# A change to a kernel

A Trainium2 kernel in raw Bass. Each change is traced through the code before it is run; then its result is given, and at the end why.

## The inputs

From the reference program:

~~~python
D_MODEL = 1024
BATCH = 1
SEQ = 128
DEPTH = 2
DEC_BATCH = 1
DEC_SEQ = 512
PAST_LEN = 256
GRID_W = 64
HEAD_DIM = 64
W_A = D_MODEL // 4
W_B = D_MODEL // 2
W_C = D_MODEL - W_A - W_B
H_A = W_A // HEAD_DIM
HD_A = HEAD_DIM
RWKV_DECAY_LORA = 64
RWKV_ICLR_LORA = 64
RWKV_GATE_LORA = 128
DECAY_SCALE = 0.606531
H_B = W_B // HEAD_DIM
DV = HEAD_DIM
DK = HEAD_DIM // 2
ROPE_PAIRS = DK // 4
ROPE_BASE = 10000.0
Q_BLOCK = 128
LRU_BW = HEAD_DIM
LRU_BLOCKS = W_C // LRU_BW
CONV_W = 4
CONV_LEFT = 2
LRU_C = 8.0
PEER_HEADS = 8
PEER_N_KEYS = 128
PEER_TOPK = 16
PEER_DQ = 256
N_EXPERTS = PEER_N_KEYS ** 2
PEER_BLOCK = 128
D_IN = 3 * W_A + 3 * W_B + 2 * W_C
SPLIT_POINTS = (W_A, 2 * W_A, 3 * W_A, 3 * W_A + W_B, 3 * W_A + 2 * W_B, 3 * W_A + 3 * W_B, 3 * W_A + 3 * W_B + W_C)
RMS_EPS = 1e-6
GN_EPS = 64e-5
kernel_name = 'hybrid_diffusion_rwkv7_diffattn_rglru_peer_step'
~~~

The reference program's inputs, by name, type and shape:

~~~text
x_prompt: float32 [1, 128, 1024]
x_sample: float32 [1, 512, 1024]
c: float32 [1, 1024]
cache_k: float32 [1, 2, 8, 256, 64]
cache_v: float32 [1, 2, 8, 256, 64]
state_rwkv: float32 [1, 2, 2, 4, 64, 64]
state_lru: float32 [1, 2, 2, 256]
c_ctx: float32 [1024]
mod_w: float32 [2, 1024, 6144]
mod_b: float32 [2, 6144]
norm1_g: float32 [2, 1024]
norm2_g: float32 [2, 1024]
w_in: float32 [2, 1024, 2816]
w_out: float32 [2, 1024, 1024]
rwkv_w0: float32 [2, 2, 256]
rwkv_wA: float32 [2, 2, 1024, 64]
rwkv_wB: float32 [2, 2, 64, 256]
rwkv_a0: float32 [2, 2, 256]
rwkv_aA: float32 [2, 2, 1024, 64]
rwkv_aB: float32 [2, 2, 64, 256]
rwkv_gA: float32 [2, 1024, 128]
rwkv_gB: float32 [2, 128, 256]
rwkv_kk: float32 [2, 256]
rwkv_ka: float32 [2, 256]
rwkv_rk: float32 [2, 4, 64]
rwkv_ln_g: float32 [2, 256]
diff_lq1: float32 [2, 32]
diff_lk1: float32 [2, 32]
diff_lq2: float32 [2, 32]
diff_lk2: float32 [2, 32]
diff_subln_g: float32 [2, 64]
lru_conv_w: float32 [2, 4, 256]
lru_conv_b: float32 [2, 256]
lru_wa: float32 [2, 2, 4, 64, 64]
lru_ba: float32 [2, 2, 256]
lru_wx: float32 [2, 2, 4, 64, 64]
lru_bx: float32 [2, 2, 256]
lru_lambda: float32 [2, 2, 256]
peer_wq: float32 [2, 1024, 2048]
peer_keys: float32 [2, 8, 2, 128, 128]
peer_u: float32 [2, 16384, 1024]
peer_v: float32 [2, 16384, 1024]
final_norm_g: float32 [1024]
~~~

## The kernel

This version passes the check below. Parts that the changes do not touch are left out, as marked.

~~~python
from contextlib import ExitStack
import numpy as np
import concourse.bass as bass
from concourse import mybir
F32 = mybir.dt.float32
U32 = mybir.dt.uint32
F32R = mybir.dt.float32r
ALU = mybir.AluOpType
ACT = mybir.ActivationFunctionType
AX = mybir.AxisListType
P = 128
D = 1024
DEPTH = 2
NS = 512
NPR = 128
NT = NS + NPR
TILES = NT // P
PAST = 256
# ... lines 19 to 23 left out
HB = 8
CB = 4
DK = 32
# ... lines 27 to 94 left out
def load_stage(g, l):
# ... lines 96 to 103 left out
    with nc.Block() as block:
# ... lines 105 to 127 left out
        def _(act):
# ... lines 129 to 132 left out
            nc.scalar.activation(g.tiny[:, 2:4], g.tiny[:, 0:2], ACT.Exp).then_inc(ex, 1)
            nc.scalar.activation(g.nsp2[:, :], v("lam"), ACT.Exp, scale=-1.0).then_inc(silu, 1)
            act.wait_ge(silu, 2)
            c.did(nc.scalar.activation(g.nsp[:, :], g.nsp2[:, :], ACT.Ln, bias=1.0))
def gemm_plain(g, name, weights, n_out, R, rhs, take, n=NT, wring=None, extra=None):
# ... lines 138 to 140 left out
    with ExitStack() as st, nc.Block() as block:
# ... lines 142 to 167 left out
        def _(ve):
            ve.sem_inc(taken, R)
            with ve.Fori(0, n_out // R) as i:
                for j in range(R):
                    ve.wait_ge(ready, i * R + (j + 1))
                    take(ve, i * R + j, g.flat[:, 1024 * j:1024 * j + n]).then_inc(taken, 1)
# ... lines 174 to 185 left out
def gemm(g, name, weights, n_out, R, SR, rhs, take):
# ... lines 187 to 189 left out
    with ExitStack() as st, nc.Block() as block:
# ... lines 191 to 201 left out
        def _(act):
            act.sem_inc(ready, SR)
            with act.Fori(0, n_out // R) as i:
                for j in range(R):
                    act.wait_ge(w_in[j], i * 16 + 16)
                    act.wait_ge(ready, i * R + (j + 1))
                    nc.scalar.activation(hi[:, j % SR, :, :], raw[:, j, :, :], ACT.Copy).then_inc(w_hi, 1)
# ... lines 209 to 238 left out
def mod_stage(g, l):
# ... lines 240 to 243 left out
    with nc.Block() as block:
        @block.vector
        def _(ve):
# ... lines 247 to 249 left out
            for i, (name, part) in enumerate((("n1", 1), ("n2", 4))):
                c.then(ve.tensor_scalar(g.gain[:, i, :, :], g.modT[:, part * KC:(part + 1) * KC, :], 1.0, None, ALU.add))
                c.then(ve.tensor_tensor(g.gain[:, i, :, :], g.gain[:, i, :, :],
                                        v(name).unsqueeze(2).broadcast_to([P, KC, 2]), ALU.mult))
def norm_stage(g, name, out, gain, shift, low=None):
# ... lines 255 to 257 left out
    with ExitStack() as st, nc.Block() as block:
# ... lines 259 to 263 left out
        def _(act):
# ... lines 265 to 270 left out
            for kc in range(KC):
# ... lines 272 to 276 left out
                if low is not None:
                    act.wait_ge(normed, 2 * kc + 1)
                    nc.scalar.activation(out[:, kc, :], raw(kc), ACT.Copy).then_inc(normed, 1)
# ... lines 280 to 287 left out
        def _(ve):
            c = Counter(ve, steps)
            ve.wait_ge(sum_ready, KC)
            c.did(ve.tensor_scalar(rs[:, 0, :], g.flat[:, 0:NT], 1.0 / D, RMS_EPS, ALU.mult, ALU.add))
# ... lines 292 to 304 left out
def split_stage(g, name, src, hi, lo):
    nc = g.nc
    high = g.sem(f"{name}_high")
    with nc.Block() as block:
        @block.scalar
        def _(act):
            for kc in range(KC):
                nc.scalar.activation(hi[:, kc, :], src[:, kc, :], ACT.Copy).then_inc(high, 1)
# ... lines 313 to 318 left out
def proj_stage(g, l):
# ... lines 320 to 324 left out
    with ExitStack() as st, nc.Block() as block:
# ... lines 326 to 335 left out
        def _(act):
            for c in range(NP):
# ... lines 338 to 340 left out
                nc.scalar.activation(hi[:, c % 2, :, :], raw[:, :, :], ACT.Copy).then_inc(w_hi, 1)
# ... lines 342 to 412 left out
        for bank, (a, b) in enumerate(((0, NS), (NS, NT))):
            mm = pe.matmul(g.ps[:, first_bank + 2 * c + bank, 0:b - a], g.bones, src(c)[:, a:b], start=True, stop=True)
        mm.then_inc(done, 1)
def subln_stage(g):
    nc = g.nc
    sq, sums, steps, roots = (g.sem(f"subln_{x}") for x in ("squared", "summed", "steps", "roots"))
    with ExitStack() as st, nc.Block() as block:
# ... lines 420 to 431 left out
        def _(ve):
            k = Counter(ve, steps)
            for c in range(CB):
                ve.wait_ge(sums, c + 1)
                k.did(ve.tensor_scalar(s[:, c, :], g.flat[:, 1024 * c:1024 * c + NT], 1.0 / HD, SUB_EPS, ALU.mult, ALU.add))
# ... lines 437 to 441 left out
def lru_stage(g, l):
# ... lines 443 to 446 left out
    with ExitStack() as st, nc.Block() as block:
# ... lines 448 to 485 left out
        def _(act):
# ... lines 487 to 490 left out
            for c in range(CC):
                for dr in range(2):
# ... lines 493 to 496 left out
                    for q, dst, bias in ((0, ga, "ba"), (1, gi, "bx")):
                        act.wait_ge(gate_mm, n + 1)
                        nc.scalar.activation(dst[:, :], g.flat[:, 1024 * (n % 4):1024 * (n % 4) + NT], ACT.Sigmoid,
# ... lines 500 to 502 left out
                    s.did(nc.scalar.activation(a[:, :], ga[:, :], ACT.Exp, scale=g.nsp[:, col:col + 1]))
# ... lines 504 to 553 left out
def rwkv_prepare(g, l, keep):
# ... lines 555 to 559 left out
    with ExitStack() as st, nc.Block() as block:
# ... lines 561 to 588 left out
                    rows = slice(dr * HD, (dr + 1) * HD)
                    for c in range(CA):
                        sums(wb[rows, q, c * P:(c + 1) * P], t1[rows, 0, :] if q == 0 else g.proj[rows, LA, :])
            for c in range(CA):
                sums(gb[:, c * P:(c + 1) * P], t1[:, 1, :])
            for c in range(CA):
                pe.wait_ge(sq, c + 1)
                sums(g.bones, e[:, c, 0, :])
        @block.scalar
        def _(act):
            nc.scalar.activation(t1[:, 0, :], g.proj[:, LW, :], ACT.Tanh).then_inc(first, 1)
            nc.scalar.activation(t1[:, 1, :], g.proj[:, LG, :], ACT.Sigmoid).then_inc(first, 1)
            n = 0
            for q, dst, bias in ((0, lw, "w0"), (1, aa, "a0")):
                for i in range(4):
                    act.wait_ge(zs, n + 1)
                    nc.scalar.activation(dst[:, i, :], g.flat[:, 1024 * (n % 4):1024 * (n % 4) + NT], ACT.Sigmoid,
                                         bias=v(bias, i, i + 1)).then_inc(z_tk, 1)
                    n += 1
            for c in range(CA):
                act.wait_ge(zs, n + 1)
                nc.scalar.activation(gt[:, c, :], g.flat[:, 1024 * (n % 4):1024 * (n % 4) + NT], ACT.Copy).then_inc(z_tk, 1)
                n += 1
            for c in range(CA):
                act.wait_ge(kk_tk, c + 1)
                nc.scalar.activation(e[:, c, 0, :], e[:, c, 1, :], ACT.Sqrt).then_inc(roots, 1)
            for i in range(4):
                act.wait_ge(logs, 2 * i + 2)
                nc.scalar.activation(e[:, i % 2, 2, :], e[:, i % 2, 0, :], ACT.Exp, scale=-1.0).then_inc(exps, 1)
                act.wait_ge(exps, 3 * i + 1)
                nc.scalar.activation(e[:, i % 2, 0, :], e[:, i % 2, 0, :], ACT.Exp).then_inc(exps, 1)
                nc.scalar.activation(e[:, i % 2, 1, :], e[:, i % 2, 1, :], ACT.Exp).then_inc(exps, 1)
        @block.vector
        def _(ve):
            k = Counter(ve, kks)
            ve.wait_ge(loaded, 48)
            for c in range(CA):
                k.then(ve.tensor_scalar(kk[:, c, :], g.proj[:, K0 + c, :], v("kk", c, c + 1), None, ALU.mult))
                ve.tensor_tensor(e[:, c, 0, :], kk[:, c, :], kk[:, c, :], ALU.mult).then_inc(sq, 1)
            for c in range(CA):
                n = 10 + c
                ve.wait_ge(zs, n + 1)
                ve.tensor_scalar(e[:, c, 1, :], g.flat[:, 1024 * (n % 4):1024 * (n % 4) + NT], 1e-12, None, ALU.max).then_inc(kk_tk, 1)
            for c in range(CA):
                ve.wait_ge(roots, c + 1)
                k.then(ve.reciprocal(e[:, c, 1, :], e[:, c, 0, :]))
                k.then(ve.tensor_tensor(kk[:, c, :], kk[:, c, :], e[:, c, 1, :], ALU.mult))
            k.then(ve.tensor_scalar(lw[:, :, :], lw[:, :, :], -DECAY_SCALE, None, ALU.mult))
            def log_sums(i):
                dr = i // 2
                o, m, x = e[:, i % 2, 0, :], sc[:, dr, :], lw[:, i, :]
                if dr:
                    o, m, x = o[:, ::-1], m[:, ::-1], x[:, ::-1]
                if i >= 2:
                    ve.wait_ge(kks, k.n)
                ve.tensor_tensor_scan(o, m, x, 0.0, ALU.mult, ALU.add).then_inc(logs, 1)
                ve.wait_ge(logs, 2 * i + 1)
                ve.tensor_tensor(e[:, i % 2, 1, :], e[:, i % 2, 0, :], lw[:, i, :], ALU.subtract).then_inc(logs, 1)
            def tiled(x):
                return x.rearrange("p (t n) -> p t n", n=P)
            log_sums(0)
            for i in range(4):
                dr, c = divmod(i, 2)
                if i < 3:
                    log_sums(i + 1)
                ve.wait_ge(exps, 3 * i + 3)
                ep, em, en = (e[:, i % 2, j, :] for j in range(3))
                k.did(ve.tensor_tensor(ar[:, dr, c, :, 1, :], tiled(g.proj[:, R0 + c, :]), tiled(ep), ALU.mult))
                k.did(ve.scalar_tensor_tensor(ar[:, dr, c, :, 0, :], tiled(kk[:, c, :]), -1.0, tiled(em), ALU.mult, ALU.mult))
                k.did(ve.tensor_copy(pc[:, dr, c, :], ep.rearrange("p (n t) -> p n t", t=CH)[:, :, 0 if dr else CH - 1]))
                b, kh = g.proj[:, BH0 + i, :], g.proj[:, KH0 + i, :]
                k.then(ve.tensor_tensor(b, kk[:, c, :], aa[:, i, :], ALU.mult))
                k.did(ve.tensor_tensor(b, b, en, ALU.mult))
                k.then(ve.tensor_scalar(kh, aa[:, i, :], v("ka", c, c + 1), g.omka[:, c:c + 1], ALU.mult, ALU.add))
                k.then(ve.tensor_tensor(kh, kh, g.proj[:, K0 + c, :], ALU.mult))
                k.then(ve.tensor_tensor(kh, kh, en, ALU.mult))
HOPS = [("pairs", "V"), ("lower", "VA"), ("square1", "VA"), ("square2", "VA"), ("square3", "VA"), ("square4", "VA"),
        ("square5", "V"), ("inverse", "V")] + [(x + str(i), "V") for i in range(2) for x in ("rhs", "sa", "state")]
SLOTS = [(step, dr, name, by) for step in range(TILES) for dr in range(2) for name, by in HOPS]
UNITS = [(h, t) for t in range(TILES) for h in range(HB)]
# ... lines 669 to 676 stand in the diff
    ar, gt, pc = keep
    ready, byv, bya = g.sem("products_ready"), g.sem("by_vector"), g.sem("by_scalar")
    loaded, zeroed, stored, own, final = (g.sem(f"scan_{x}") for x in ("loaded", "zeroed", "stored", "steps", "final_states"))
    scale = DK ** -0.5
# ... lines 681 to 687 stand in the diff
        mb = g.sb(st, "mb", [P, CA, 2, 2, P])
        mk = g.sb(st, "mk", [P, CA, 2, 2, P])
        pw = g.sb(st, "pw", [P, HA, P])
        pwt = g.sb(st, "pwt", [P, HA, P])
        x = g.sb(st, "x", [P, HA, P])
        bt = g.sb(st, "bt", [P, 2, CA * P])
        sz = g.sb(st, "sz", [P, 2, CA, P])
        szt = g.sb(st, "szt", [P, CA, P])
        rh = g.sb(st, "rh", [P, CA * P])
        sa = g.sb(st, "sa", [P, CA * P])
        p = g.sb(st, "p", [P, 2, 2, NS + PAST])
        pt = g.sb(st, "pt", [P, 2, NS + PAST])
        mx = g.sb(st, "mx", [P, 2, 4])
        sm = g.sb(st, "sm", [P, 2, 4])
        heads = [(c, h, slice(h * HD, (h + 1) * HD)) for c in range(CA) for h in range(2)]
        def tile(step, dr):
            return TILES - 1 if step == TILES - 1 else (step if dr == 0 else NS // P - 1 - step)
        def half(i, dr):
            return i if dr == 0 else 1 - i
        def nk(t):
            return P if t == TILES - 1 else NS + PAST
        @block.sync
        def _(sync):
            sync.dma_start(mask[:, :, :], d["consts"][:, CI["maskF"][0]:CI["maskF"][0] + 4 * P]).then_inc(loaded, 16)
            sync.dma_start(low[:, :, :], d["consts"][:, CI["lowF"][0]:CI["lowF"][0] + 2 * P]).then_inc(loaded, 16)
            sync.wait_ge(zeroed, 1)
            for h in range(2):
                rows = slice(h * HD, (h + 1) * HD)
                sync.dma_start(sz[rows, :, :, h * HD:(h + 1) * HD], d["state_rwkv"][l, h]).then_inc(loaded, 16)
            sync.wait_ge(final, 4)
            for h in range(2):
                rows = slice(h * HD, (h + 1) * HD)
                sync.dma_start(d["new_rwkv"][l, h], sz[rows, :, :, h * HD:(h + 1) * HD]).then_inc(stored, 16)
            sync.wait_ge(stored, 32)
        @block.tensor
        def _(pe):
            def hop(name, dr, t):
                bh = lambda c: g.proj[:, BH0 + 2 * dr + c, t * P:(t + 1) * P]
                kh = lambda c: g.proj[:, KH0 + 2 * dr + c, t * P:(t + 1) * P]
                if name == "pairs":
                    for src, banks in ((bh, (A, B)), (kh, (C, O))):
                        for c, h, rows in heads:
                            mm = pe.matmul(g.ps[:, banks[h], c * 2 * P:(c + 1) * 2 * P], src(c)[rows, :],
                                           ar[rows, dr, c, t, :, :], start=True, stop=True)
                elif name == "lower":
                    for c, h, rows in heads:
                        pe.matmul(g.ps[:, (A, B)[h], c * P:(c + 1) * P], ar[rows, dr, c, t, 0, :], bh(c)[rows, :],
                                  start=True, stop=True)
                    for i, src in enumerate((bh, kh)):
                        for c in range(CA):
                            mm = pe.transpose(g.ps[:, C, (2 * i + c) * P:(2 * i + c + 1) * P], src(c), g.ident)
                elif name.startswith("square") or name == "inverse":
                    n = 6 if name == "inverse" else int(name[6:])
                    for h in range(HA):
                        cols = slice(h * P, (h + 1) * P)
                        p0 = mb[:, h // 2, h % 2, 0, :] if n == 1 else pw[:, h, :]
                        p1 = pwt[:, h, :]
                        if n >= 2:
                            mm = pe.matmul(g.ps[:, C, cols], p1, x[:, h, :], start=True, stop=True)
                        if n <= 4:
                            mm = pe.matmul(g.ps[:, A, cols], p1, p0, start=True, stop=True)
                        if n <= 5:
                            mm = pe.matmul(g.ps[:, B, cols], p0, p1, start=True, stop=True)
                else:
                    i = int(name[-1])
                    hf = half(i, dr)
                    hs = slice(hf * HD, (hf + 1) * HD)
                    if name.startswith("rhs"):
                        for c in range(CA):
                            pe.matmul(g.ps[hs, A, c * P:(c + 1) * P], ar[:, dr, c, t, 0, hs], sz[:, dr, c, :],
                                      start=(c == 0), stop=False, skip_group_check=True)
                        for c, h, rows in heads:
                            at = c * P + h * HD
                            mm = pe.matmul(g.ps[hs, A, at:at + HD], mk[:, c, h, 0, hs], g.vtok[:, t, at:at + HD],
                                           start=False, stop=(c == CA - 1 and h == 1), skip_group_check=True)
                    elif name.startswith("sa"):
                        for c, h, rows in heads:
                            at = c * P + h * HD
                            mm = pe.matmul(g.ps[hs, B, at:at + HD], x[:, 2 * c + h, hs], rh[:, at:at + HD],
                                           start=(at == 0), stop=(c == CA - 1 and h == 1), skip_group_check=True)
                    else:
                        for c in range(CA):
                            cols = slice(c * P, (c + 1) * P)
                            pe.matmul(g.ps[:, C, cols], bt[hs, 0, cols], sa[hs, cols],
                                      start=(c == 0), stop=False, skip_group_check=True)
                            pe.matmul(g.ps[:, C, cols], bt[hs, 1, cols], g.vtok[hs, t, cols],
                                      start=False, stop=(c == CA - 1), skip_group_check=True)
                        for c in range(CA):
                            at = c * P + hf * HD
                            mm = pe.matmul(g.ps[:, O, at:at + HD], sz[:, dr, c, :], ar[:, dr, c, t, 1, hs],
                                           start=(i == 0 and c == 0), stop=False, skip_group_check=True)
                        if i == 1:
                            for c, h, rows in heads:
                                at = c * P + h * HD
                                for j, (lhs, m) in enumerate(((sa[:, at:at + HD], mb), (g.vtok[:, t, at:at + HD], mk))):
# ... lines 783 to 794 stand in the diff
                if t == TILES - 1:
                    mm = pe.matmul(g.ps[:, S, 0:P], q, g.proj[rows, B0 + h // 2, NS:NT], start=True, stop=True)
                else:
# ... lines 798 to 818 stand in the diff
                else:
                    vs = [g.vtok[:, k, col] for k in range(NS // P)] + [g.vctx[:, k, h * HD:(h + 1) * HD] for k in range(PAST // P)]
                for k, vk in enumerate(vs):
                    mm = pe.matmul(g.ps[base:base + HD, S + 1, (2 + u % 2) * P:(3 + u % 2) * P], vk, pt[:, u % 2, k * P:(k + 1) * P],
                                   start=(k == 0), stop=(k == len(vs) - 1), skip_group_check=True)
                mm.then_inc(o_ready, 1)
            pe.wait_ge(loaded, 64)
            nv = na = 0
            for slot, (step, dr, name, by) in enumerate(SLOTS):
                if nv:
                    pe.wait_ge(byv, nv)
                if na:
                    pe.wait_ge(bya, na)
# ... lines 832 to 844 stand in the diff
                if "A" in by:
                    act.wait_ge(ready, slot + 1)
                    if name == "lower":
                        dst, src = bt[:, :, :], g.ps[:, C, :]
                    else:
                        dst, src = pw[:, :, :], g.ps[:, A, :]
                    nc.scalar.activation(dst, src, ACT.Copy).then_inc(bya, 1)
                for what, u, c in attention_parts(slot):
                    _, t = UNITS[u]
                    if what == "scores":
# ... lines 855 to 867 stand in the diff
            def take(step, dr, name):
                t = tile(step, dr)
                if name == "pairs":
                    for dst, banks in ((mb, (A, B)), (mk, (C, O))):
                        for h in range(2):
                            last = ve.tensor_tensor(dst[:, :, h, :, :].rearrange("p c a t -> p c (a t)"),
                                                    g.ps[:, banks[h], :].rearrange("p (c n) -> p c n", c=CA),
                                                    mask[:, dr, :].unsqueeze(1).broadcast_to([P, CA, 2 * P]), ALU.mult)
                    if step == TILES - 1:
                        last = ve.memset(sz[:, dr, :, :], 0.0)
                elif name == "lower":
                    for h in range(2):
                        ve.tensor_tensor(pwt[:, h::2, :], g.ps[:, (A, B)[h], 0:2 * P].rearrange("p (c n) -> p c n", c=CA),
                                         low[:, dr, :].unsqueeze(1).broadcast_to([P, CA, P]), ALU.mult)
                    last = ve.tensor_tensor(x[:, :, :], mb[:, :, :, 0, :].rearrange("p c h t -> p (c h) t"),
                                            g.ident.unsqueeze(1).broadcast_to([P, HA, P]), ALU.add)
                elif name.startswith("square") or name == "inverse":
                    if name != "inverse":
                        last = ve.tensor_copy(pwt[:, :, :], g.ps[:, B, :])
                    if name != "square1":
                        last = ve.tensor_tensor(x[:, :, :], x[:, :, :], g.ps[:, C, :].rearrange("p (h n) -> p h n", h=HA), ALU.add)
                else:
                    i = int(name[-1])
                    hf = half(i, dr)
                    hs = slice(hf * HD, (hf + 1) * HD)
                    if name.startswith("rhs"):
                        last = ve.tensor_copy(rh[hs, :], g.ps[hs, A, 0:CA * P])
                    elif name.startswith("sa"):
                        last = ve.tensor_copy(sa[hs, :], g.ps[hs, B, 0:CA * P])
                    else:
                        o.did(ve.tensor_tensor(szt[:, :, :], sz[:, dr, :, :],
                                               g.ps[:, C, 0:CA * P].rearrange("p (c n) -> p c n", c=CA), ALU.add))
                        if i == 1:
                            out = g.outT[:, 0:CA, t * P:(t + 1) * P]
                            o.did(ve.tensor_tensor(out, out, g.ps[:, O, 0:CA * P].rearrange("p (c n) -> p c n", c=CA), ALU.add))
                        o.wait()
                        ch = 2 * t + hf
                        for c in range(CA):
# ... lines 906 to 912 stand in the diff
                ve.tensor_scalar(mx[:, u % 2, 2 + c:3 + c], mx[:, u % 2, c:c + 1], scale, None, ALU.mult).then_inc(m_ready, 1)
            def combine(u):
                n = nk(UNITS[u][1])
                ve.wait_ge(e_done, 2 * u + 2)
                o.then(ve.reciprocal(sm[:, u % 2, 2:4], sm[:, u % 2, 0:2]))
# ... lines 918 to 927 stand in the diff
            o.did(ve.memset(rh[:, :], 0.0))
            o.did(ve.memset(sa[:, :], 0.0))
            o.then(ve.memset(g.outT[:, 0:CA, :], 0.0))
            ve.wait_ge(loaded, 64)
            for slot, (step, dr, name, by) in enumerate(SLOTS):
                ve.wait_ge(ready, slot + 1)
                last = take(step, dr, name)
                last.then_inc(byv, 1)
                if step == TILES - 1 and name == "state1":
                    ve.wait_ge(byv, slot + 1)
# ... lines 938 to 948 stand in the diff
    sb_, ss, steps, sq, roots = (g.sem(f"rwkv_out_{x}") for x in ("bonus_in", "summed", "steps", "squared", "roots"))
    taken = g.sem("rwkv_out_taken")
    with ExitStack() as st, nc.Block() as block:
        bo = g.sb(st, "bo", [P, CA, NT])
        s2 = g.sb(st, "s2", [P, CA, NT])
        @block.tensor
        def _(pe):
            n = 0
            for src, sem in ((lambda c: bo[:, c, :], sb_), (lambda c: g.outT[:, c, :], None), (lambda c: s2[:, c, :], sq)):
                for c in range(CA):
                    if sem is not None:
                        pe.wait_ge(sem, c + 1)
                    if n >= 4:
                        pe.wait_ge(taken, n - 3)
                    for bank, (a, b) in enumerate(((0, NS), (NS, NT))):
                        mm = pe.matmul(g.ps[:, 2 * (n % 4) + bank, 0:b - a], g.bones, src(c)[:, a:b], start=True, stop=True)
                    mm.then_inc(ss, 1)
                    n += 1
        @block.scalar
        def _(act):
            for c in range(CA):
                act.wait_ge(taken, 3 + c)
                nc.scalar.activation(s2[:, c, :], g.outT[:, c, :], ACT.Square).then_inc(sq, 1)
            for c in range(CA):
                act.wait_ge(taken, 5 + c)
                nc.scalar.activation(s2[:, c, :], s2[:, c, :], ACT.Sqrt).then_inc(roots, 1)
        @block.vector
        def _(ve):
            k = Counter(ve, steps)
            flat = lambda n: g.flat[:, 1024 * (n % 4):1024 * (n % 4) + NT]
            for c in range(CA):
                ve.scalar_tensor_tensor(bo[:, c, :], g.proj[:, R0 + c, :], v("rk", c, c + 1), g.proj[:, K0 + c, :],
                                        ALU.mult, ALU.mult).then_inc(sb_, 1)
            for c in range(CA):
                ve.wait_ge(ss, c + 1)
                ve.tensor_tensor(bo[:, c, :], flat(c), g.proj[:, V0 + c, :], ALU.mult).then_inc(taken, 1)
            for c in range(CA):
                ve.wait_ge(ss, 3 + c)
                ve.scalar_tensor_tensor(g.outT[:, c, :], flat(2 + c), -1.0 / HD, g.outT[:, c, :], ALU.mult, ALU.add).then_inc(taken, 1)
            for c in range(CA):
                ve.wait_ge(ss, 5 + c)
                ve.tensor_scalar(s2[:, c, :], flat(4 + c), 1.0 / HD, GN_EPS, ALU.mult, ALU.add).then_inc(taken, 1)
            for c in range(CA):
                ve.wait_ge(roots, c + 1)
                k.then(ve.reciprocal(s2[:, c, :], s2[:, c, :]))
                k.then(ve.scalar_tensor_tensor(g.outT[:, c, :], g.outT[:, c, :], v("lng", c, c + 1), s2[:, c, :], ALU.mult, ALU.mult))
                k.then(ve.tensor_tensor(g.outT[:, c, :], g.outT[:, c, :], bo[:, c, :], ALU.add))
                k.did(ve.tensor_tensor(g.outT[:, c, :], g.outT[:, c, :], gt[:, c, :], ALU.mult))
def residual_take(g, part):
    def take(ve, oc, sums):
        for a, b in ((0, H2), (H2, NS), (NS, NT)):
            c, h = int(a >= NS), a // H2
            x = g.xT[:, bass.ds(oc, 1), a:b]
            i = ve.scalar_tensor_tensor(x, sums[:, h:h + 1, a - h * H2:b - h * H2], g.modT[:, bass.ds(part * KC + oc, 1), c], x,
                                        ALU.mult, ALU.add)
        return i
    return take
def select_stage(g, l, qT, sel):
    nc, d = g.nc, g.dram
    loaded, sc_ready, sc_taken, steps = (g.sem(f"sel_{x}") for x in ("keys_loaded", "scores_ready", "scores_taken", "steps"))
    dif, ex, out_ready, tr, tr_tk = (g.sem(f"sel_{x}") for x in ("differences", "exps", "selected", "transposed", "transposes_taken"))
    NC = 2 * PH
    with ExitStack() as st, nc.Block() as block:
        kt = g.sb(st, "kt", [P, NC, P])
        s = g.sb(st, "s", [P, NC, NKEY])
        s2 = g.sb(st, "s2", [P, NKEY])
        v16 = g.sb(st, "v16", [P, NC, TOPK])
        i16 = g.sb(st, "i16", [P, NC, TOPK], U32)
        if16 = g.sb(st, "if16", [P, NC, TOPK])
        cand = g.sb(st, "cand", [P, PH, TOPK * TOPK])
        c2 = g.sb(st, "c2", [P, TOPK * TOPK])
        top = g.sb(st, "top", [P, PH, TOPK])
        pos = g.sb(st, "pos", [P, PH, TOPK], U32)
        hi = g.sb(st, "hi", [P, 2, PH, TOPK], U32)
        hif = g.sb(st, "hif", [P, 2, PH, TOPK])
        oh = g.sb(st, "oh", [P, PH, TOPK, TOPK])
        res = g.sb(st, "res", [P, 3, PH, TOPK])
        sm = g.sb(st, "sm", [P, 2, PH])
        @block.sync
        def _(sync):
            sync.dma_start(kt[:, :, :], d["peer_keys"][l]).then_inc(loaded, 16)
        @block.tensor
        def _(pe):
            pe.wait_ge(loaded, 16)
            for t in range(TILES + 1):
                if t < TILES:
                    if t >= 1:
                        pe.wait_ge(sc_taken, t)
                    for i in range(NC):
                        mm = pe.matmul(g.flat[:, i * P:(i + 1) * P], qT[:, i, t * P:(t + 1) * P], kt[:, i, :], start=True, stop=True)
# ... lines 1039 to 1047 left out
        def _(act):
            for t in range(TILES):
# ... lines 1050 to 1052 left out
                nc.scalar.activation(s[:, :, :], g.flat[:, 0:NC * P], ACT.Copy).then_inc(sc_taken, 1)
                act.wait_ge(dif, t + 1)
                nc.scalar.activation(res[:, 2, :, :], res[:, 2, :, :], ACT.Exp).then_inc(ex, 1)
                act.wait_ge(tr, t + 1)
                nc.scalar.activation(sel[:, :, t * P:(t + 1) * P], g.ps[:, 4, 0:3 * P], ACT.Copy).then_inc(tr_tk, 1)
        @block.vector
        def _(ve):
            k = Counter(ve, steps)
            def top16(values, scratch, best, index):
                k.then(ve.max(best[:, 0:8], values))
                k.did(ve.max_index(index[:, 0:8], best[:, 0:8], values))
                k.then(ve.match_replace(scratch, best[:, 0:8], values, NEG))
# ... lines 1065 to 1067 left out
            for t in range(TILES):
# ... lines 1069 to 1086 left out
                for c in range(2):
                    rank = hif[:, c, :, :].rearrange("p h k -> p (h k)").unsqueeze(2).broadcast_to([P, PH * TOPK, TOPK])
                    flat = oh[:, :, :, :].rearrange("p h k m -> p (h k) m")
                    k.then(ve.tensor_tensor(flat, rank, iota16, ALU.is_equal))
# ... lines 1091 to 1105 left out
def gates_stage(g, l, sel):
# ... lines 1107 to 1110 left out
    with ExitStack() as st, nc.Block() as block:
# ... lines 1112 to 1135 left out
        def _(pe):
            def tile(t, q, i):
                for o in range(NO):
# ... lines 1139 to 1141 left out
                    for n in range(OCT):
                        at = OCT * P * (o % OP) + n * P
                        mm = pe.matmul(g.flat[:, at:at + P], oa[:, o % 2, n, :], ob[:, o % 2, n, :], start=True, stop=True)
# ... lines 1145 to 1147 left out
        def _(act):
# ... lines 1149 to 1151 left out
            def tile(t, q, i):
                act.wait_ge(store[q], i * 16 + 16)
                for o in range(NO):
# ... lines 1155 to 1157 left out
                    nc.scalar.activation(dst, g.flat[:, at:at + OCT * P].rearrange("p (n b) -> p n b", n=OCT), ACT.Copy).then_inc(taken, 1)
# ... lines 1159 to 1168 left out
def experts_stage(g, l, acc):
    nc, d = g.nc, g.dram
    T = 2
    B = T * GB
# ... lines 1173 to 1175 left out
    g_in = [g.sem(f"g_loaded{i}") for i in range(T)]
# ... lines 1177 to 1179 left out
    with ExitStack() as st, nc.Block() as block:
        u = g.sb(st, "u", [P, B, KC, P])
        v = g.sb(st, "v", [P, B, D])
        gw = g.sb(st, "gw", [P, T, TILES, GB, GT_N])
# ... lines 1184 to 1187 left out
        LAST = NG // T - 1
# ... lines 1189 to 1193 left out
        def _(sync):
# ... lines 1195 to 1197 left out
            with sync.Fori(0, NG // T) as i:
                for j in range(B):
                    if j % GB == 0:
                        q = j // GB
                        sync.wait_ge(weighed, i * B + (q + 1) * GB)
                        sync.dma_start(gw[:, q, :, :, :].rearrange("p t b n -> p (t b n)"),
                                       d["gates"][:, bass.ds(i * T + q, 1), :, :].rearrange("p g t m -> p (g t m)")).then_inc(g_in[q], 16)
# ... lines 1205 to 1209 left out
        def _(pe):
# ... lines 1211 to 1219 left out
            def output(i, q):
                pe.wait_ge(v_lo, i * B + ((q + 1) * GB + B))
                pe.wait_ge(w_lo, i * B + ((q + 1) * GB + 2))
                for n in range(YN):
                    t, half = divmod(n, 2)
                    m = q * YN + n
                    pe.wait_ge(y_taken, i * (T * YN) + (m + 1))
# ... lines 1227 to 1240 left out
        def _(act):
            act.sem_inc(h_taken, 2)
            act.sem_inc(h_ready, 2)
            act.sem_inc(y_ready, T * YN)
            def u_high(i, j):
# ... lines 1246 to 1248 left out
                nc.scalar.activation(u2[0][:, j % 2, :, :], u[:, j, :, :], ACT.Copy).then_inc(u_hi, 1)
            def v_high(i, q):
                i, q = i + q // T, q % T
                act.wait_ge(y_ready, i * (T * YN) + (q + 1) * YN)
                for j in range(q * GB, (q + 1) * GB):
                    act.wait_ge(v_in[j], i * 16 + 16)
                    nc.scalar.activation(v2[0][:, j, :], v[:, j, :], ACT.Copy).then_inc(v_hi, 1)
            def group(i, q, last, u_ahead=True):
                for b in range(GB):
# ... lines 1258 to 1264 left out
                    act.wait_ge(y_ready, i * (T * YN) + (q + 1) * YN)
                    nc.scalar.activation(w2[0][:, j, :], hh[:, j % 2, :], ACT.Copy).then_inc(w_hi, 1)
# ... lines 1267 to 1279 left out
        def _(ve):
# ... lines 1281 to 1287 left out
            def v_low(i, q):
                i, q = i + q // T, q % T
# ... lines 1290 to 1303 left out
            def take(i, q):
                for n in range(YN):
                    t, half = divmod(n, 2)
                    m = q * YN + n
                    ve.wait_ge(y_ready, i * (T * YN) + (m + 1 + T * YN))
# ... lines 1309 to 1325 left out
def fold_stage(g, acc):
    nc = g.nc
    tr, tk = g.sem("fold_transposed"), g.sem("fold_taken")
    with nc.Block() as block:
        @block.tensor
        def _(pe):
            for t in range(TILES):
                if t >= 4:
                    pe.wait_ge(tk, t - 3)
                for kc in range(KC):
                    at = 1024 * (t % 4) + kc * P
                    mm = pe.transpose(g.flat[:, at:at + P], acc[:, t, kc * P:(kc + 1) * P], g.ident)
                mm.then_inc(tr, 1)
        @block.vector
        def _(ve):
            for t in range(TILES):
                ve.wait_ge(tr, t + 1)
                c = int(t == TILES - 1)
                for kc in range(KC):
                    at = 1024 * (t % 4) + kc * P
                    x = g.xT[:, kc, t * P:(t + 1) * P]
                    i = ve.scalar_tensor_tensor(x, g.flat[:, at:at + P], g.modT[:, 5 * KC + kc, c:c + 1], x, ALU.mult, ALU.add)
                i.then_inc(tk, 1)
def build(nc, dram, upto=99):
    ctx = ExitStack()
    with ctx:
        g = Program(nc, ctx, dram)
        g.ps = ctx.enter_context(nc.psum_tensor("ps", [P, 8, 512], F32))
        g.flat = g.ps[:, :, :].rearrange("p b n -> p (b n)")
# ... lines 1355 to 1428 left out
def constants():
# ... lines 1430 to 1441 left out
    pair = (i % DK) // 2
    n = np.arange(NT)
    parts = {
# ... lines 1445 to 1449 left out
        "cos": np.cos(ang).T[pair], "sin": np.sin(ang).T[pair],
    }
    return np.concatenate([np.asarray(parts[k], np.float32) for k in CI], axis=1)
def kernel(**inputs):
# ... lines 1454 to 1481 left out
    arrays = {
        "consts": constants(),
        "vecs": np.concatenate([cols[k] for k in VI], axis=2),
        "x": x.T.reshape(KC, P, NT).transpose(1, 0, 2),
# ... lines 1486 to 1521 left out
~~~

## The check

Each version is built for the chip and then run in the instruction-level simulator with its race detector on. The run must end, and the outputs must be finite and agree with the reference within bounds. A version can fail by a data race, a semaphore race, a deadlock, NaN or inf, wrong values, a read of memory that it has not written, or a refusal by the build. The simulator fills memory that was never written with NaN and refuses most reads of bytes that still belong to an earlier tile.

## Change 1, to the kernel above

~~~diff
--- before.py
+++ after.py
@@ -669,8 +669,13 @@
 def attention_parts(slot):
     u, part = divmod(slot, 3)
     if part < 2:
-        return [("scores", u, part)] if u < len(UNITS) else []
-    return [(what, u - lag, None) for what, lag in (("combine", 0), ("transpose", 1), ("values", 2)) if 0 <= u - lag < len(UNITS)]
+        parts = [("values", u - 2, None)] if part == 1 else []
+        parts += [("scores", u, part)]
+    else:
+        parts = [("combine", u, None), ("transpose", u - 1, None)]
+    return [p for p in parts if 0 <= p[1] < len(UNITS)]
+def pair(slot):
+    return 4 + 2 * (slot % 2)
 assert len(SLOTS) >= 3 * (len(UNITS) + 2)
 def mix_stage(g, l, keep):
     nc, d = g.nc, g.dram
@@ -681,7 +686,7 @@
     s_ready, m_ready, e_done = g.sem("scores_ready"), g.sem("row_max_ready"), g.sem("exps_ready")
     comb, t_ready = g.sem("probs_combined"), g.sem("probs_transposed")
     pt_ready, o_ready, o_taken = g.sem("probsT_ready"), g.sem("attn_out_ready"), g.sem("attn_out_taken")
-    A, B, C, O, S, T = 0, 1, 2, 3, 4, 6
+    A, B, C, O = 0, 1, 2, 3
     with ExitStack() as st, nc.Block() as block:
         mask = g.sb(st, "mask", [P, 2, 2 * P])
         low = g.sb(st, "low", [P, 2, P])
@@ -783,12 +788,8 @@
                                     mm = pe.matmul(g.ps[rows, O, c * P:(c + 1) * P], lhs, m[:, c, h, 1, :],
                                                    start=False, stop=(c == CA - 1 and j == 1), skip_group_check=True)
                 mm.then_inc(ready, 1)
-            def scores(u, c):
+            def scores(u, c, S):
                 h, t = UNITS[u]
-                if 2 * u + c:
-                    pe.wait_ge(e_done, 2 * u + c)
-                if u >= 3 and c == 0:
-                    pe.wait_ge(o_taken, u - 2)
                 base = (h % 2) * HD + c * DK
                 rows = slice(base, base + DK)
                 q = g.proj[rows, Q0 + h // 2, t * P:(t + 1) * P]
@@ -798,21 +799,16 @@
                     pe.matmul(g.ps[:, S, :], q, g.proj[rows, B0 + h // 2, 0:NS], start=True, stop=True)
                     mm = pe.matmul(g.ps[:, S + 1, 0:PAST], q, g.kctx[rows, h // 2, :], start=True, stop=True)
                 mm.then_inc(s_ready, 1)
-            def transpose(u):
+            def transpose(u, T):
                 _, t = UNITS[u]
                 pe.wait_ge(comb, u + 1)
-                if u >= 1:
-                    pe.wait_ge(pt_ready, u)
                 for k in range(nk(t) // P):
                     mm = pe.transpose(g.ps[:, T + k // 4, (k % 4) * P:(k % 4 + 1) * P], p[:, u % 2, 0, k * P:(k + 1) * P], g.ident)
                 mm.then_inc(t_ready, 1)
-            def values(u):
+            def values(u, S):
                 h, t = UNITS[u]
                 col = slice(256 + h * HD, 256 + (h + 1) * HD)
                 pe.wait_ge(pt_ready, u + 1)
-                pe.wait_ge(e_done, min(2 * (u + 3), 2 * len(UNITS)))
-                if u >= len(UNITS) - 2:
-                    pe.wait_ge(o_taken, u)
                 base = (h % 2) * HD
                 if t == TILES - 1:
                     vs = [g.vtok[:, t, col]]
@@ -832,13 +828,20 @@
                 hop(name, dr, tile(step, dr))
                 nv += "V" in by
                 na += "A" in by
+                for what, u, c in (attention_parts(slot - 2) if slot >= 2 else []):
+                    if what == "scores":
+                        pe.wait_ge(e_done, 2 * u + c + 1)
+                    elif what == "transpose":
+                        pe.wait_ge(pt_ready, u + 1)
+                    elif what == "values":
+                        pe.wait_ge(o_taken, u + 1)
                 for what, u, c in attention_parts(slot):
                     if what == "scores":
-                        scores(u, c)
+                        scores(u, c, pair(slot))
                     elif what == "transpose":
-                        transpose(u)
+                        transpose(u, pair(slot))
                     elif what == "values":
-                        values(u)
+                        values(u, pair(slot))
         @block.scalar
         def _(act):
             for slot, (step, dr, name, by) in enumerate(SLOTS):
@@ -855,13 +858,13 @@
                         act.wait_ge(m_ready, 2 * u + c + 1)
                         if u >= 2 and c == 0:
                             act.wait_ge(t_ready, u - 1)
-                        nc.scalar.activation(p[:, u % 2, c, 0:nk(t)], g.flat[:, S * 512:S * 512 + nk(t)], ACT.Exp,
+                        nc.scalar.activation(p[:, u % 2, c, 0:nk(t)], g.flat[:, pair(slot) * 512:pair(slot) * 512 + nk(t)], ACT.Exp,
                                              bias=mx[:, u % 2, 2 + c:3 + c], scale=scale, accum_out=sm[:, u % 2, c:c + 1]).then_inc(e_done, 1)
                     elif what == "transpose":
                         act.wait_ge(t_ready, u + 1)
                         if u >= 2:
                             act.wait_ge(o_ready, u - 1)
-                        nc.scalar.activation(pt[:, u % 2, 0:nk(t)], g.flat[:, T * 512:T * 512 + nk(t)], ACT.Copy).then_inc(pt_ready, 1)
+                        nc.scalar.activation(pt[:, u % 2, 0:nk(t)], g.flat[:, pair(slot) * 512:pair(slot) * 512 + nk(t)], ACT.Copy).then_inc(pt_ready, 1)
         @block.vector
         def _(ve):
             o = Counter(ve, own)
@@ -906,7 +909,7 @@
                             last = ve.scalar_tensor_tensor(sz[:, dr, c, :], szt[:, c, :], pc[:, dr, c, ch:ch + 1],
                                                            g.bones, ALU.mult, ALU.mult)
                 return last
-            def row_max(u, c):
+            def row_max(u, c, S):
                 _, t = UNITS[u]
                 ve.wait_ge(s_ready, 2 * u + c + 1)
                 o.then(ve.tensor_reduce(mx[:, u % 2, c:c + 1], g.flat[:, S * 512:S * 512 + nk(t)], AX.X, ALU.max, negate=True))
@@ -918,10 +921,12 @@
                 o.then(ve.tensor_scalar(p[:, u % 2, 1, 0:n], p[:, u % 2, 1, 0:n], sm[:, u % 2, 3:4], g.lam[:, 1:2], ALU.mult, ALU.mult))
                 ve.scalar_tensor_tensor(p[:, u % 2, 0, 0:n], p[:, u % 2, 0, 0:n], sm[:, u % 2, 2:3], p[:, u % 2, 1, 0:n],
                                         ALU.mult, ALU.add).then_inc(comb, 1)
-            def out(u):
+            def out(u, S):
                 h, t = UNITS[u]
                 base = (h % 2) * HD
                 ve.wait_ge(o_ready, u + 1)
+                if u + 2 < len(UNITS):
+                    ve.wait_ge(s_ready, 2 * (u + 2) + 2)
                 ve.tensor_copy(g.outT[base:base + HD, CA + h // 2, t * P:(t + 1) * P],
                                g.ps[base:base + HD, S + 1, (2 + u % 2) * P:(3 + u % 2) * P]).then_inc(o_taken, 1)
             ve.memset(sz[:, :, :, :], 0.0).then_inc(zeroed, 1)
@@ -938,11 +943,11 @@
                     ve.sem_inc(final, 2)
                 for what, u, c in attention_parts(slot):
                     if what == "scores":
-                        row_max(u, c)
+                        row_max(u, c, pair(slot))
                     elif what == "combine":
                         combine(u)
                     elif what == "values":
-                        out(u)
+                        out(u, pair(slot))
 def rwkv_finish(g, keep):
     nc, v = g.nc, g.v
     ar, gt, pc = keep
~~~

### Trace

1. Hunks in order.
 - `attention_parts`: "values" of unit u-2 moves from part 2 to part 1, ahead of scores; part 2 keeps combine u and transpose u-1. `pair(slot)` gives bank 4 (even) or 6 (odd).
 - Constants `S, T` removed.
 - PE `scores`, `transpose`, `values` take the bank as an argument; waits on `e_done`, `o_taken`, `pt_ready` removed.
 - The PE slot loop gains waits derived from `attention_parts(slot - 2)`.
 - The scalar exp and the pt copy read `pair(slot) * 512`.
 - `row_max` and `out` take a bank; `out` gains a wait on `s_ready`.
 - The vector loop passes `pair(slot)`.

2. Schedule. HOPS has 14 entries, so SLOTS has 5*2*14 = 140; UNITS has 40. Scores(u,0) falls at slot 3u, values(u-2) and scores(u,1) at 3u+1, combine u and transpose(u-1) at 3u+2. Hence transpose u is at 3u+5 and values u at 3u+7. The last are transpose 39 at 122 and values 39 at 124, below 140. The filter `0 <= p[1] < len(UNITS)` drops values(-2) at slot 1, values(-1) at slot 4, transpose(-1) at slot 2, and scores(40). Every unit gets each part once.

3. Names. Every printed use of S or T sits in a function with that parameter, or was replaced by `pair(slot)`. The `pair` in `constants` is local. No dangling name remains. Addresses: 6*512+768 = 3840, within the 4096 columns of `flat`; transposes fill T with four blocks and T+1 with two. The highest bank is 7; hops use 0 to 3.

4. Does reuse of a pair wait for every reader? Slot s shares its pair with s-2.
 - Slot 3u follows 3u-2, which held values(u-3) and scores(u-1,1). The new waits are `o_taken` >= u-2 and `e_done` >= 2u. Out(u-3) makes `o_taken` u-2, and exp(u-1,1) makes `e_done` 2u.
 - Slot 3u+1 follows 3u-1, with transpose(u-2): `pt_ready` >= u-1, which is its copy.
 - Slot 3u+2 follows 3u, with scores(u,0): `e_done` >= 2u+1.
 The row maximum also reads the scores, but exp waits on `m_ready`, which comes after the reduce through `o.then`. Thus `e_done` covers both readers.

5. First trips. Slot 0 writes banks 4,5; slot 1 writes 6,7; slot 2 waits `e_done` 1 and writes nothing; slot 3 waits `e_done` 2 and writes 6,7; slot 4 writes 4,5, whose slot 0 reader was covered at slot 2. Slot 5 waits `e_done` 3, and transpose 0 goes to 6,7. Middle: slot 31 (u=10) waits `pt_ready` 9, and writes values(8), then scores(10,1) to 6,7; slot 33 waits `o_taken` 9 and `e_done` 22. These agree.

6. Tail. Slot 118 holds values 37 and scores(39,1). Slot 120 has no parts of its own; is the wait skipped? The loop over `attention_parts(slot - 2)` does not depend on the current slot's parts, so slot 120 waits `e_done` 80 and `o_taken` 38. Slot 121 waits `pt_ready` 39 before values 38; slot 122 needs `comb` 40; slot 124 waits `pt_ready` 40; slot 126 waits `o_taken` 40. Nothing is left open.

7. Shared bank within slot 3u+1: values(u-2) in S+1 columns 256 to 511, scores in S+1 columns 0 to 255. Can `out` read S+1 while PE writes scores there? The Trainium skill's PSUM page says bank plus quadrant is what collides, disjoint columns included. For u=8, `ve.wait_ge(s_ready, 2 * (u + 2) + 2)` asks 22, the count that scores(10,1) posts, the last write of that slot. For u=38 and 39 no scores share the slot, and the guard `u + 2 < len(UNITS)` drops the wait.

8. Can the scalar exp read S+1 while `out` reads it? Exp(u+2,1) waits `m_ready`. On the vector queue `out` precedes `row_max`, because "values" comes first in the list, and `m_ready` is posted after the reduce has been waited for. The PSUM page gives a strict queue, and by the vector page the next op starts once the pipe empties; by then the copy's reads are over. Visibility of the copy's write is not at issue, since exp does not read outT. The pt copy of slot s-2 on these banks ended before PE wrote.

9. Written bits. The values group opens with `start=(k == 0)` and ends at its last k before scores starts. Scores' `start=True` then clears bits across S+1, which would break an open group, yet none is open. The PSUM page says only bits are cleared and data stays readable, so `out` gets the finished sums. For t=4, scores write bank S alone and exp reads 128 columns.

10. What else did the removed waits protect?
 - `mx[:, u%2]`: row_max(u,0) follows `s_ready` 2u+1, posted after PE waited `e_done` 2u at slot 3u; exp(u-2) is finished. Scores(u,1) no longer waits for exp(u,0), but c=1 uses columns 1 and 3, apart from c=0's 0 and 2.
 - `p` and `sm`: exp(u,0) keeps `t_ready` >= u-1, after transpose(u-2), itself after combine(u-2).
 - `pt`: the copy keeps `o_ready` >= u-1; values keeps `pt_ready` >= u+1.
 No SBUF buffer loses its order.

11. Deadlock? `out` at slot 3u+7 needs `s_ready` from PE's same slot; PE there waits only on slot 3u+5's copy and then on nothing from `out`. PE's wait on `o_taken` comes at 3u+9. Combine u (slot 3u+2) needs exp(u,1) of slot 3u+1, whose `m_ready` the vector has already posted. Transpose u at 3u+5 needs that combine. PE's next hop waits `byv`, posted before that slot's attention on the vector queue; `ready` is posted before PE's new waits. The scalar copy at 3u+5 needs `o_ready` u-1, from values(u-2) at 3u+1. Every dependency points to an earlier slot or earlier in the same slot, so no cycle forms.

12. Semaphores: `e_done` and `pt_ready` rise only on scalar, `o_taken` only on vector, `s_ready` only on PE, each in program order. Every new wait names a count with one producer.

13. Weighing: no fault found. The riskiest new access is `out` reading S+1 in the slot where scores also use that bank. It is closed on the PE side by `ve.wait_ge(s_ready, 2 * (u + 2) + 2)` and on the scalar side by exp's `m_ready` wait after `row_max`. The remaining doubt is whether the detector accepts queue order for that copy's read. The forecast is a pass.

Verdict before the run: it passes the check (chance of passing: 92 in 100).

### Result

The version passed the check.

## Why change 1 passed

A near version failed with a data race:

~~~text
PsumBankConflict: PSUM bank conflict (core 0): DVE READ(ps) and the earlier PE WRITE(ps) both use PSUM bank 7, partitions 0-31, and nothing orders them: the earlier instruction is PE instruction #1912 and engine DVE is only synchronized with PE instructions through #1910.
Prior Instruction I-1966 :  PE Matmult out=[dt.float32@ps_set+3584:[[4096, 128], [1, 256]]] in=[dt.float32@kctx_28_set+33024:[[1024, 32], [1, 256]], dt.float32@proj_14_set+455040:[[14080, 32], [1, 128]]] start_tensor_calc=True stop_tensor_calc=True tile_size=(32, 128) tile_position=(32, 0)  update:S[scores_ready]++1
[cut]
~~~

From that version to this one:

~~~diff
--- before.py
+++ after.py
@@ -926,4 +926,6 @@
                 base = (h % 2) * HD
                 ve.wait_ge(o_ready, u + 1)
+                if u + 2 < len(UNITS):
+                    ve.wait_ge(s_ready, 2 * (u + 2) + 2)
                 ve.tensor_copy(g.outT[base:base + HD, CA + h // 2, t * P:(t + 1) * P],
                                g.ps[base:base + HD, S + 1, (2 + u % 2) * P:(3 + u % 2) * P]).then_inc(o_taken, 1)
~~~

The fragile place is an odd-part slot such as 31. There PE writes values(8) into bank 7, columns 256 to 383, then scores(10,1) into bank 7, columns 0 to 255. `o_ready` is posted after values alone, so `out(8)` could read bank 7 while the scores are still being written. `ve.wait_ge(s_ready, 2 * (u + 2) + 2)` asks for 22, which scores(10,1) posts with its last matmul. The guard drops the wait only for u = 38 and 39, whose slots hold no scores.

The near version lacks those two lines. Its message shows a PE matmul at `ps_set+3584`, bank 7, 256 columns, fed by `kctx` and updating `scores_ready`: the second scores matmul. The DVE was synchronized only through #1910, and the write is #1912. The cut message does not print the DVE instruction. It is the `out` copy: the hops use banks 0 to 3, `row_max` waits for `s_ready`, and the added wait stands just before that copy.

The deciding rule is on the Trainium skill's PSUM page: two engines on one bank and quadrant collide, disjoint columns included. The message names the shared bank and partitions, and not the columns that the DVE reads. The reuse of each pair two slots later is covered by the waits from `attention_parts(slot - 2)`.

The trace in hindsight. The forecast was right. Step 7 decided it, naming the shared bank and the wait that closes it.

Step 8 is false in one link: "the next op starts once the pipe empties". The vector page says a next op that is not held starts earlier. For even heads `out` reads PSUM and writes SBUF from quadrant 0, as the following reduce does, so by that page's model the reduce is not held. What remains is the in-order queue, and exp's wait on `m_ready`, posted after `o.then` has waited for the reduce.

The pass settles the doubt in step 13 for the simulator: its detector accepts that order. It settles nothing for the chip. Steps 4 and 8 rest on `o.then` waiting for its own instruction, and the definition of `Counter` is not among the printed lines.

To carry over. To be checked when two producers on PE are moved into the same PSUM bank and quadrant within one slot: the reader of the first waits for the last write of the second, or PE waits for that reader before the second, even where their columns are disjoint.
